# A change to a kernel

A Trainium2 kernel in Tile. Each change is traced through the code before it is run; then its result is given, and at the end why.

## The inputs

From the reference program:

~~~python
D_MODEL = 1024
BATCH = 1
SEQ = 1024
DEPTH = 1
HEAD_DIM = 64
N_Q_HEADS = 8
N_KV_HEADS = 2
WINDOW = 128
ATT_BLOCK = 128
N_BUCKETS = 32
MAX_DISTANCE = 128
REC_HEADS = 4
REC_KEY_DIM = 128
REC_VAL_DIM = 128
REC_CHUNK = 64
D_FF = 2816
PLE_DIM = 256
EPS = 1e-6
ATT_Q_W = N_Q_HEADS * HEAD_DIM
ATT_KV_W = N_KV_HEADS * HEAD_DIM
REC_K_W = REC_HEADS * REC_KEY_DIM
REC_V_W = REC_HEADS * REC_VAL_DIM
IN_W = ATT_Q_W + 2 * ATT_KV_W + 2 * REC_K_W + 2 * REC_V_W + 2 * D_MODEL
kernel_name = "hybrid_swa_hgrn2_macaron_block"
_drawn_inputs = setup_inputs
def setup_inputs(seed: int = 0) -> dict:
    key = jax.random.key(seed)
    ks = jax.random.split(key, 24)
    f32 = jnp.float32
    def nrm(k, shape, scale):
        return jax.random.normal(k, shape, f32) * scale
    def gain(k, shape):
        return 1.0 + 0.05 * jax.random.normal(k, shape, f32)
    return {
        "x": nrm(ks[0], (BATCH, SEQ, D_MODEL), 1.0),
        "p": nrm(ks[1], (DEPTH, BATCH, SEQ, PLE_DIM), 1.0),
        "rel_bias": nrm(ks[2], (N_BUCKETS, N_Q_HEADS), 0.5),
        "lb_param": nrm(ks[3], (DEPTH + 1, REC_K_W), 1.0),
        "norm_ffn1": gain(ks[4], (DEPTH, D_MODEL)),
        "w_ffn1_in": nrm(ks[5], (DEPTH, D_MODEL, 2 * D_FF), D_MODEL ** -0.5),
        "w_ffn1_out": nrm(ks[6], (DEPTH, D_FF, D_MODEL), D_FF ** -0.5),
        "norm_mix": gain(ks[7], (DEPTH, D_MODEL)),
        "w_in": nrm(ks[8], (DEPTH, D_MODEL, IN_W), D_MODEL ** -0.5),
        "attn_sinks": nrm(ks[9], (DEPTH, N_Q_HEADS), 1.0),
        "rec_norm": gain(ks[10], (DEPTH, REC_VAL_DIM)),
        "w_att_proj": nrm(ks[11], (DEPTH, ATT_Q_W, D_MODEL), ATT_Q_W ** -0.5),
        "w_rec_proj": nrm(ks[12], (DEPTH, REC_V_W, D_MODEL), REC_V_W ** -0.5),
        "w_out": nrm(ks[13], (DEPTH, D_MODEL, D_MODEL), D_MODEL ** -0.5),
        "norm_ffn2": gain(ks[14], (DEPTH, D_MODEL)),
        "w_ffn2_in": nrm(ks[15], (DEPTH, D_MODEL, 2 * D_FF), D_MODEL ** -0.5),
        "w_ffn2_out": nrm(ks[16], (DEPTH, D_FF, D_MODEL), D_FF ** -0.5),
        "norm_ple": gain(ks[17], (DEPTH, D_MODEL)),
        "w_ple_gate": nrm(ks[18], (DEPTH, D_MODEL, D_MODEL), D_MODEL ** -0.5),
        "w_ple_proj": nrm(ks[19], (DEPTH, PLE_DIM, D_MODEL), PLE_DIM ** -0.5),
        "norm_final": gain(ks[20], (D_MODEL,)),
    }
def setup_inputs(seed=0):
    import zlib
    import numpy as np
    out = dict(_drawn_inputs(seed))
    spreads = {}
    factors = {'norm_ffn1': 2.678,
     'attn_sinks': 8.0,
     'rec_norm': 3.9,
     'norm_ffn2': 3.284,
     'norm_ple': 54.312,
     'rel_bias': 3.733}
    for name, (base, spread) in spreads.items():
        noise = np.random.default_rng([zlib.crc32(name.encode()), seed]).standard_normal(out[name].shape)
        drawn = base * np.exp(spread * noise) if base else spread * noise
        out[name] = __import__('jax').numpy.asarray(drawn.astype(out[name].dtype))
    for name, factor in factors.items():
        out[name] = (out[name] * factor).astype(out[name].dtype)
    return out
~~~

## The kernel

This version passes the check below. Parts that the changes do not touch are left out, as marked.

~~~python
from contextlib import ExitStack
import concourse.bass as bass
import concourse.tile as tile
from concourse import bass_utils, mybir
from concourse._compat import with_exitstack
F32 = mybir.dt.float32
F32R = mybir.dt.float32r
I32 = mybir.dt.int32
AF = mybir.ActivationFunctionType
ALU = mybir.AluOpType
AX = mybir.AxisListType
P = 128
T = 1024
HB = 512
D = 1024
DC = D // P
DFF = 2816
FC = DFF // P
# ... lines 19 to 23 left out
NB = T // P
HALVES = (slice(0, HB), slice(HB, T))
R_FFN1, R_MIX, R_FFN2, R_PLE, R_FINAL, R_LB0, R_LB1, R_REC = 0, 8, 16, 24, 32, 40, 44, 48
N_ROWS = 49
class InOrder:
    def __init__(self, tc, engine):
        self.tc, self.engine = tc, engine
# ... lines 31 to 35 left out
class Engines:
    def __init__(self, tc):
        self.tensor, self.sync, self.gpsimd = tc.nc.tensor, tc.nc.sync, tc.nc.gpsimd
        self.scalar, self.vector = InOrder(tc, tc.nc.scalar), InOrder(tc, tc.nc.vector)
@with_exitstack
def kernel_body(ctx: ExitStack, tc: tile.TileContext, x, p, rel_bias, lb_param, norm_ffn1, w_ffn1_in,
                      w_ffn1_out, norm_mix, w_in, attn_sinks, rec_norm, w_att_proj, w_rec_proj, w_out,
                      norm_ffn2, w_ffn2_in, w_ffn2_out, norm_ple, w_ple_gate, w_ple_proj, norm_final,
                      c_ident, c_onehot, c_negrow, c_levels, out):
    nc = Engines(tc)
# ... lines 46 to 51 stand in the diff
    dram = ctx.enter_context(tc.tile_pool(name="dram", bufs=1, space=bass.MemoryType.DRAM))
    def blk(dt=F32, name="blk"):
        return blk_pool.tile([P, T], dt, name=name, tag="blk")
    def scr(name="scr"):
        return scr_pool.tile([P, HB], F32, name=name, tag="scr")
    def bank():
        return psum.tile([P, HB], F32, name="ps", tag="ps")
    def f32(t):
        return t.bitcast(F32)
    ident = const.tile([P, P], F32, name="ident")
    nc.sync.dma_start(ident, c_ident)
    levels = const.tile([P, 320], I32, name="levels")
    warm = const.tile([P, 1], F32, name="warm")
    nc.vector.memset(warm, 0.0)
    nc.scalar.activation(warm, warm, AF.Silu)
    def split(src, dt_hi, dt_lo, hi_eng=None, lo_eng=None):
# ... lines 68 to 73 stand in the diff
        return lambda raw: nc.sync.dma_start(raw.rearrange("p (k c) -> p k c", c=P), cols(*a, **kw))
    def load_aq(i):
        def load(raw):
            rv = raw.rearrange("p (k j c) -> p k j c", j=2, c=64)
            for j in range(2):
                nc.sync.dma_start(rv[:, :, j, :], cols(w_in[0], C_AQ + (4 * j + i) * 64, 64))
        return load
    def load_att_proj(c):
        def load(raw):
            for j in range(2):
                nc.sync.dma_start(
                    raw[64 * j:64 * j + 64, :].rearrange("p (k c) -> p k c", c=P),
                    w_att_proj[0, 256 * j:256 * j + 256, c * P:(c + 1) * P].rearrange("(k p) c -> p k c", p=64))
# ... lines 87 to 96 stand in the diff
    HEAD = (("ri", C_RI), ("rf", C_RF), ("rq", C_RQ), ("rg", C_RG))
    GATES = [f"g{n}{c}" for c in range(DC) for n in "ab"]
    MIX = ["av", "ak", "aq0", "aq1", *GATES[0:3], "aq2", *GATES[3:6], "aq3"]
    MIX += [f"{n}{hh}" for hh in range(4) for n, _ in HEAD] + GATES[6:]
    def plan_mix():
        c0 = {f"{n}{hh}": c + hh * P for hh in range(4) for n, c in HEAD}
        c0.update({f"g{n}{c}": (C_GA, C_GB)["ab".index(n)] + c * P for c in range(DC) for n in "ab"})
        c0.update({"av": C_AV, "ak": C_AK})
        for key in MIX:
            yield key, DC, load_aq(int(key[2])) if key[:2] == "aq" else load_cols(w_in[0], c0[key])
# ... lines 107 to 113 stand in the diff
            for c in range(DC):
# ... lines 115 to 152 stand in the diff
        return (wh, xs[k][0]), (wh, xs[k][1]), (wl, xs[k][0])
    side = []
    def side_step():
        if side:
            side[0][0] -= 1
            if side[0][0] == 0:
                side.pop(0)[1]()
    def gemm_steps(w, kc, xs, ps):
        for k in range(kc):
            for n, (wk, xk) in enumerate(passes(w, k, xs)):
                for b in range(2):
                    nc.tensor.matmul(ps[b], wk, xk[:, HALVES[b]], start=(k == 0 and n == 0),
# ... lines 165 to 170 stand in the diff
        for _ in gemm_steps(w, kc, xs, ps):
            pass
        return ps
    def sums(acc, nt=NB):
        v = small.tile([P, nt], F32, name="st_v", tag="st_v")
        for t0 in range(0, nt, 4):
            n = min(4, nt - t0)
            ps = bank()
            for t in range(n):
                nc.tensor.transpose(ps[:, t * P:(t + 1) * P], acc[:, (t0 + t) * P:(t0 + t + 1) * P], ident)
            nc.vector.tensor_reduce(v[:, t0:t0 + n], ps[:, 0:n * P].rearrange("p (t q) -> p t q", q=P), AX.X,
                                    ALU.add)
        return v
    def rsqrt_steps(v, n_feat, nt=NB):
        nc.vector.tensor_scalar(v, v, 1.0 / n_feat, EPS, ALU.mult, ALU.add)
        bits = small.tile([P, nt], I32, name="st_b", tag="st_b")
        nc.vector.tensor_scalar(bits, v.bitcast(I32), -0.5, 1597463007.0, ALU.mult, ALU.add)
        r = bits.bitcast(F32)
        nc.vector.tensor_scalar_mul(v, v, -0.5)
        for _ in range(3):
            yield
# ... lines 192 to 195 left out
            nc.vector.scalar_tensor_tensor(rn, r2, 1.5, r, ALU.add, ALU.mult)
            r = rn
        return r
    def rsqrt(v, n_feat, nt=NB):
        steps = rsqrt_steps(v, n_feat, nt)
        while True:
            try:
                next(steps)
            except StopIteration as e:
                return e.value
    def stats(acc, n_feat, nt=NB):
        return rsqrt(sums(acc, nt), n_feat, nt)
    def bcast(r, name):
        rb = blk(name=name)
        for b in range(2):
            ps = bank()
            for t in range(4):
                nc.tensor.transpose(ps[:, t * P:(t + 1) * P], r[:, 4 * b + t:4 * b + t + 1].to_broadcast([P, P]),
                                    ident)
            nc.scalar.copy(rb[:, HALVES[b]], ps)
        return rb
    R = {}
    def stats_later(acc, first_at=5, then=3):
        def first():
            R["r"] = stats(acc, D)
        def second():
            R["rstd"] = bcast(R["r"], "rstd")
        R.pop("rstd", None)
        side.extend([[first_at, first], [then, second]])
    def add_square(acc, h, c):
        if c == 0:
            nc.scalar.activation(acc, h, AF.Square)
        else:
            for b, sl in enumerate(HALVES):
                sq = scr("sq")
                nc.scalar.activation(sq, h[:, sl], AF.Square)
                (nc.vector if b and c == DC - 1 else nc.gpsimd).tensor_add(acc[:, sl], acc[:, sl], sq)
    def prep(h, gcol, name):
        hi = blk(F32R, name + "h")
        lo = blk(F32R, name + "l")
        for sl in HALVES:
            nc.scalar.activation(hi[:, sl], h[:, sl], AF.Copy, scale=gcol)
        for sl in HALVES:
            nc.vector.scalar_tensor_tensor(lo[:, sl], h[:, sl], gcol, f32(hi)[:, sl], ALU.mult, ALU.subtract)
# ... lines 240 to 256 stand in the diff
    nc.sync.dma_start(rows[R_LB0:R_LB0 + 8, :], lb_param.rearrange("l (c q) -> (l c) q", q=P))
    nc.sync.dma_start(rows[R_REC:R_REC + 1, :], rec_norm)
    nc.sync.dma_start(levels, c_levels)
    rel_t = const.tile([32, 8], F32, name="rel_t")
    nc.sync.dma_start(rel_t, rel_bias)
    onehot = blk(name="onehot")
    nc.sync.dma_start(onehot[0:32, 0:384], c_onehot)
    nc.sync.dma_start(onehot[0:8, 384:768], c_negrow)
    sinks = const.tile([P, 8], F32, name="sinks")
    nc.sync.dma_start(sinks, attn_sinks.to_broadcast([P, 8]))
    pcol = const.tile([P, N_ROWS], F32, name="pcol")
    def gain(r, c):
        return pcol[:, r + c:r + c + 1]
# ... lines 270 to 312 stand in the diff
        nc.vector.tensor_copy(pcol[:, DC:], ps[:, DC:N_ROWS])
    lb = const.tile([P, 4], F32, name="lb")
    lb1 = const.tile([P, 4], F32, name="lb1")
    reld = dram.tile([8, P * 384], F32, name="reld")
    def parameters():
        small_params()
        ps = bank()
        nc.tensor.matmul(ps[0:8, 0:384], rel_t, onehot[0:32, 0:384], start=True, stop=True)
        relrow = small.tile([8, 384], F32, name="relrow", bufs=1)
# ... lines 322 to 324 left out
        lbm = small.tile([P, 4], F32, name="lbm", bufs=1)
        nc.vector.tensor_max(lbm, pcol[:, R_LB0:R_LB0 + 4], pcol[:, R_LB1:R_LB1 + 4])
        lbe = small.tile([P, 2, 4], F32, name="lbe", bufs=1)
        for j, r in enumerate((R_LB0, R_LB1)):
            nc.vector.tensor_sub(lbe[:, j, :], pcol[:, r:r + 4], lbm)
        nc.scalar.activation(lbe, lbe, AF.Exp)
        lbs = small.tile([P, 4], F32, name="lbs", bufs=1)
        nc.vector.tensor_add(lbs, lbe[:, 0, :], lbe[:, 1, :])
# ... lines 333 to 400 stand in the diff
    def proj_task(key):
        w = weights(key)
        ps = [bank(), bank()]
        yield from gemm_steps(w, DC, xg, ps)
        deferred.append(lambda: projected(key, ps))
    def projected(key, ps):
        if key in GATES:
            j, c = "ab".index(key[1]), int(key[2:])
            for b, sl in enumerate(HALVES):
                o = scr("gl")
                nc.vector.tensor_mul(o, ps[b], R["rstd"][:, sl])
                nc.sync.dma_start(gspill[j, c, :, sl], o)
        elif key[:2] in ("aq", "ak"):
            o = [[blk(F32R, key) for _ in range(1 if key[1] == "q" else 2)] for _ in range(2)]
            for b, sl in enumerate(HALVES):
                t = scr("qk")
                nc.vector.tensor_mul(t, ps[b], R["rstd"][:, sl])
                for j in range(2):
                    (stack_q if key[1] == "q" else stack_k)(t, o[j], j, sl)
            tasks[key] = o
        else:
            o = blk(name=key)
            for b, sl in enumerate(HALVES):
                nc.vector.tensor_mul(o[:, sl], ps[b], R["rstd"][:, sl])
            tasks[key] = o
    def rows_of(j):
        return slice(64 * j, 64 * j + 64), slice(64 - 64 * j, 128 - 64 * j)
    def stack_q(t, o, j, sl):
        own, other = rows_of(j)
        nc.scalar.copy(o[0][own, sl], t[own, :])
        nc.vector.tensor_sub(o[0][other, sl], t[own, :], f32(o[0])[own, sl])
    def stack_k(t, o, j, sl):
        own, other = rows_of(j)
        nc.scalar.copy(o[0][own, sl], t[own, :])
        nc.scalar.copy(o[0][other, sl], t[own, :])
        nc.vector.tensor_sub(o[1][own, sl], t[own, :], f32(o[0])[own, sl])
        nc.vector.tensor_sub(o[1][other, sl], t[own, :], f32(o[0])[own, sl])
    def pump(n):
        while n and queue:
            try:
                next(queue[0])
                n -= 1
            except StopIteration:
                queue.pop(0)
    def need(name):
        while name not in tasks:
            if not queue:
                flush()
            pump(1)
        return tasks.pop(name)
    def to_tok(src, name):
# ... lines 452 to 462 left out
    for j in range(2):
        src = bass.AP(reld.tensor, reld.offset + j * 4 * P * 384 + 127, [[383, P], [P * 384, 4], [1, 256]])
# ... lines 465 to 470 left out
    def attention(i, u, q, dst):
# ... lines 472 to 474 left out
        for j in range(2):
# ... lines 476 to 486 left out
            if n0 == 0:
                nc.vector.memset(sv[:, j, 0, 0:P], NEG)
                nc.vector.scalar_tensor_tensor(sv[:, j, 0, P:], pv[:, 0, P:], ATT_SCALE, bj[:, P:],
                                               ALU.mult, ALU.add)
                nc.vector.scalar_tensor_tensor(sv[:, j, 1, :], pv[:, 1, :], ATT_SCALE, bj, ALU.mult, ALU.add)
            else:
                nc.vector.scalar_tensor_tensor(
                    sv[:, j], pv, ATT_SCALE, bj.rearrange("p (o k) -> p o k", o=1).to_broadcast([P, 2, 256]),
                    ALU.mult, ALU.add)
# ... lines 496 to 504 left out
        for j in range(2):
            for m in range(2):
                nc.scalar.activation(sv[:, j, m, :], sv[:, j, m, :], AF.Exp, bias=nm4[:, j, m:m + 1],
                                     accum_out=den[:, j, m:m + 1])
# ... lines 509 to 511 left out
        nc.vector.tensor_tensor(
            out=s.rearrange("p (a k) -> p a k", k=256), in0=s.rearrange("p (a k) -> p a k", k=256),
            in1=den.rearrange("p j (n o) -> p (j n) o", o=1).to_broadcast([P, 4, 256]), op=ALU.mult)
        yield
        sts = []
        for j in range(2):
            pt = bank()
            for a in range(4):
                if n0 == 0 and a == 0:
                    continue
                nc.tensor.transpose(pt[:, a * P:(a + 1) * P], s[:, (4 * j + a) * P:(4 * j + a + 1) * P], ident)
            a0 = P if n0 == 0 else 0
            st = scr("pT")
            nc.scalar.copy(st[:, a0:], pt[:, a0:])
            sts.append(st)
        yield
        po = bank()
        for j in range(2):
            st = sts[j]
            for m in range(2):
                n = n0 + m
                ks = [kb for kb in range(2) if n - 1 + kb >= 0]
                for kb in ks:
                    nc.tensor.matmul(po[64 * j:64 * j + 64, m * P:(m + 1) * P],
                                     av[:, (n - 1 + kb) * P + 64 * j:(n - 1 + kb) * P + 64 * j + 64],
# ... lines 537 to 547 stand in the diff
        if step < 16:
            i, u = divmod(step, 4)
            if u == 0:
                q = aq.pop(0) if i == 0 else need(f"aq{i}")
                o = blk(name="att")
                outs.append(o)
            units.append(attention(i, u, q, o))
            next(units[step])
            pump(2)
        if 1 <= step <= 16:
            next(units[step - 1])
            pump(2)
        if step >= 2:
            next(units[step - 2], None)
            pump(2)
    def hgrn(hh):
# ... lines 564 to 567 left out
        k = blk(name="rk")
        for sl in HALVES:
            nc.scalar.activation(f[:, sl], f[:, sl], AF.Sigmoid)
            nc.vector.tensor_scalar(f[:, sl], f[:, sl], lb1[:, hh:hh + 1], lb[:, hh:hh + 1], ALU.mult, ALU.add)
            nc.vector.tensor_scalar(k[:, sl], f[:, sl], -1.0, 1.0, ALU.mult, ALU.add)
        nc.scalar.activation(rg, rg, AF.Sigmoid)
        yield
        vtok = to_tok(vT, "ri")
        yield
        at = blk(name="at")
        for b in range(2):
            ps = bank()
            for t in range(4):
                cs = slice((4 * b + t) * P, (4 * b + t + 1) * P)
                nc.tensor.matmul(ps[:, t * P:(t + 1) * P], k[:, cs], q[:, cs], start=True, stop=True)
            nc.vector.tensor_tensor(
                out=at[:, HALVES[b]].rearrange("p (c t) -> p c t", t=P), in0=ps.rearrange("p (c t) -> p c t", t=P),
                in1=ident.rearrange("p (o t) -> p o t", o=1).to_broadcast([P, 4, P]), op=ALU.mult)
        def upper(x, b):
            return x.rearrange("p (n x b) -> p n x b", x=2, b=b)[:, :, 1, :]
        def fold(x, b, side, factor):
            n = T // b // 2
            v = x.rearrange("p (n x b) -> p n x b", x=2, b=b)[:, :, side, :]
            w = factor[:, 0:2 * n].rearrange("p (n x) -> p n x", x=2)[:, :, 1 - side:2 - side]
            (nc.gpsimd if side else nc.vector).tensor_tensor(out=v, in0=v, in1=w.to_broadcast([P, n, b]), op=ALU.mult)
        def double(factor, n):
            fn = decays[:, T - 2 * n:T - n]
            v = factor[:, 0:2 * n].rearrange("p (n x) -> p n x", x=2)
            nc.vector.tensor_tensor(out=fn.rearrange("p (n x) -> p n x", x=1), in0=v[:, :, 0:1],
                                    in1=v[:, :, 1:2], op=ALU.mult)
# ... lines 598 to 627 left out
        def two_levels(b):
            tiles = [blk(name="q48") for _ in range(2)]
            F[2 * b] = double(F[b], T // b // 2)
            def part(i, g):
                return tiles[i][:, 0:768].rearrange("p (s g u) -> p s g u", g=3, u=32)[:, :, g, :]
# ... lines 633 to 681 left out
        ps = bank()
# ... lines 683 to 690 left out
        qs, ks = q, k
# ... lines 692 to 708 left out
        for b in range(2):
            ps = bank()
            for t in range(4):
                c = 4 * b + t
                cs = slice(c * P, (c + 1) * P)
# ... lines 714 to 716 left out
            nc.scalar.copy(o[:, HALVES[b]], ps)
        sq = blk(name="rsq")
        nc.scalar.activation(sq, o, AF.Square)
        yield
        r = stats(sq, P)
        yield
        yield
        rr = bcast(r, "rrstd")
        nc.gpsimd.tensor_mul(rg, rg, rr)
        nc.vector.scalar_tensor_tensor(o, o, gain(R_REC, 0), rg, ALU.mult, ALU.mult)
        recs.append(o)
    recs = []
    for hh in range(4):
        for _ in hgrn(hh):
            pump(2)
    atts = [split_blk(a, "as") for a in outs]
    recs = [split_blk(a, "rs") for a in recs]
    while queue:
        pump(1)
    def load_gates(c):
        g = [blk(name="gate") for _ in range(2)]
# ... lines 738 to 740 left out
    flush()
    ms = []
    gts = [load_gates(0), load_gates(1)]
    def merge(pa, pb, g):
        mh, ml = blk(F32R, "mh"), blk(F32R, "ml")
# ... lines 746 to 748 left out
        for b, sl in enumerate(HALVES):
# ... lines 750 to 752 left out
        for b, sl in enumerate(HALVES):
            nc.scalar.copy(mh[:, sl], ga[:, sl])
        for b, sl in enumerate(HALVES):
            nc.vector.tensor_sub(ml[:, sl], ga[:, sl], f32(mh)[:, sl])
        ms.append((mh, ml))
    for c in range(DC):
        if c + 2 < DC:
            gts.append(load_gates(c + 2))
        pa = gemm(f"pa{c}", 4, atts)
# ... lines 762 to 788 stand in the diff
        nc.sync.dma_start(prow[c].rearrange("p (t q) -> p t q", q=P),
                          p[0, 0, :, c * P:(c + 1) * P].rearrange("(t p) q -> p t q", p=P))
    wpraw = [blk(name="wpraw") for _ in range(2)]
    for k in range(2):
        nc.sync.dma_start(wpraw[k], w_ple_proj[0, k * P:(k + 1) * P, :])
    wps, pt, orow = [], [], {}
    def embed():
        for k in range(2):
            wps.append(split_blk(wpraw[k], "wp"))
        for j in range(2):
            ph, pl = blk(F32R, "ph"), blk(F32R, "pl")
            for b, sl in enumerate(HALVES):
                ps = bank()
                for t in range(4):
                    nc.tensor.transpose(ps[:, t * P:(t + 1) * P],
                                        prow[j][:, (4 * b + t) * P:(4 * b + t + 1) * P], ident)
                split(ps, ph[:, sl], pl[:, sl])
            pt.append((ph, pl))
    def product(w, kc, xs, sl):
        ps = bank()[:, 0:sl.stop - sl.start]
        for k in range(kc):
            for n, (wk, xk) in enumerate(passes(w, k, xs)):
                nc.tensor.matmul(ps, wk, xk[:, sl], start=(k == 0 and n == 0), stop=(k == kc - 1 and n == 2))
            side_step()
        return ps
    def turn(c, t0, n, hg):
        ps = bank()
        for t in range(n):
            nc.tensor.transpose(ps[:, t * P:(t + 1) * P], hg[:, t * P:(t + 1) * P], ident)
        for t in range(n):
            (nc.scalar.copy if t % 2 else nc.vector.tensor_copy)(
                orow[t0 + t][c // 4][:, c % 4 * P:(c % 4 + 1) * P], ps[:, t * P:(t + 1) * P])
    def final(t0, n, acc):
        v = sums(acc, n)
        yield
        r = yield from rsqrt_steps(v, D, n)
        for t in range(n):
            yield
            o = orow.pop(t0 + t)
            nc.scalar.activation(o[0], o[0], AF.Copy, scale=r[:, t:t + 1])
            nc.vector.tensor_scalar_mul(o[1], o[1], r[:, t:t + 1])
            for b, sl in enumerate(HALVES):
                nc.sync.dma_start(out[0, (t0 + t) * P:(t0 + t + 1) * P, sl], o[b])
    class Unit:
        def __init__(self, c, t0, n, acc, key, fetch):
            self.c, self.t0, self.n, self.acc, self.key, self.fetch = c, t0, n, acc, key, fetch
            self.sl, self.width = slice(t0 * P, (t0 + n) * P), n * P
        def gate(self):
            if self.key not in ws:
                ws[self.key] = weights(self.key)
            self.pg = product(ws[self.key], DC, xg, self.sl)
        def proj(self):
            c = self.c
            self.pp = bank()[:, 0:self.width]
            for k in range(2):
                for i, (j, m) in enumerate(((0, 0), (0, 1), (1, 0))):
                    nc.tensor.matmul(self.pp, wps[k][j][:, c * P:(c + 1) * P], pt[k][m][:, self.sl],
                                     start=(k + i == 0), stop=(k + i == 3))
        def add(self, meanwhile=lambda: None):
            c, acc = self.c, self.acc
            h = hT[c][:, self.sl]
            g = scr("g")[:, 0:self.width]
            nc.vector.tensor_mul(g, self.pg, R["rstd"][:, self.sl])
# ... lines 852 to 856 left out
            self.hg = scr("hg")[:, 0:self.width]
            sq = acc if c == 0 else scr("sq")[:, 0:self.width]
            nc.scalar.activation(sq, h, AF.Square)
            if c == DC - 1:
                nc.vector.tensor_scalar_mul(self.hg, h, gain(R_FINAL, c))
            else:
                nc.scalar.activation(self.hg, h, AF.Copy, scale=gain(R_FINAL, c))
            meanwhile()
            if c == DC - 1:
                nc.vector.tensor_add(acc, acc, sq)
            elif c:
                nc.gpsimd.tensor_add(acc, acc, sq)
        def end(self):
            if self.c == 0:
                for t in range(self.n):
                    if self.t0:
                        orow[self.t0 + t] = [hT[2 * (self.t0 - 4 + t) + b][:, 0:HB] for b in range(2)]
                    else:
                        o = blk(name="orow")
                        orow[t] = [o[:, sl] for sl in HALVES]
            turn(self.c, self.t0, self.n, self.hg)
            if self.c == DC - 1:
                finals.append(final(self.t0, self.n, self.acc))
# ... lines 880 to 886 stand in the diff
        us.append(Unit(c, 4 + 2 * g, 2, fa[1][:, 2 * g * P:(2 * g + 2) * P], keys[DC + c],
                       keys[DC + c + 1] if g == 0 and c < DC - 1 else None))
    finals = []
    def finish(wait=False):
        for f in finals:
            for _ in f:
                if not wait:
                    break
    for i, u in enumerate(us[:-1]):
        u.gate()
# ... lines 897 to 904 left out
        if u.fetch:
            ws[u.fetch] = weights(u.fetch)
    us[-2].proj()
    us[-2].add()
    side.append([4, lambda: (us[-3].end(), finish(), finish())])
    us[-1].gate()
# ... lines 911 to 919 left out
def _constants():
    import numpy as np
    ident = np.eye(P, dtype=np.float32)
# ... lines 923 to 925 left out
    bucket = np.where(n < 16, n, np.minimum(large, 31))
    valid = (dist >= 0) & (dist < 128)
    onehot = ((np.arange(32)[:, None] == bucket[None, :]) & valid[None, :]).astype(np.float32)
    negrow = np.broadcast_to(np.where(valid, 0.0, NEG).astype(np.float32), (8, 384))
    s = np.arange(P)[:, None]
    lev = []
    def mask(width, b, low):
        u = np.arange(width).reshape(-1, 2, b)[:, 1, :].reshape(-1)[None, :]
        lev.append(((s % width) // (2 * b) == u // (2 * b)) & low)
# ... lines 935 to 942 left out
def kernel(**inputs):
# ... lines 944 to 950 left out
    for name, a in [(n, inputs[n]) for n in _INS] + _constants():
        a = _np.ascontiguousarray(a)
        arrays[f"in_{name}_dram"] = a
        args.append(nc.dram_tensor(f"in_{name}_dram", a.shape, _mybir.dt.from_np(a.dtype),
                                   kind="ExternalInput").ap())
    args.append(nc.dram_tensor("out_0_dram", (1, T, D), F32, kind="ExternalOutput").ap())
# ... lines 957 to 960 left out
~~~

## The check

Each version is built for the chip and then run in the instruction-level simulator with its race detector on. The run must end, and the outputs must be finite and agree with the reference within bounds. A version can fail by a data race, a semaphore race, a deadlock, NaN or inf, wrong values, a read of memory that it has not written, or a refusal by the build. The simulator fills memory that was never written with NaN and refuses most reads of bytes that still belong to an earlier tile. Tile gives a tile its slot at its first write; tiles of one tag take their slots in the order in which the code first writes them, while other ready work may be reordered; a deadlock over slots is found when the kernel is built.

## Change 1, to the kernel above

~~~diff
--- before.py
+++ after.py
@@ -46,6 +46,7 @@
     const = ctx.enter_context(tc.tile_pool(name="const", bufs=1))
     blk_pool = ctx.enter_context(tc.tile_pool(name="blk", bufs=38))
     stage = ctx.enter_context(tc.tile_pool(name="stage", bufs=3))
+    wpool = ctx.enter_context(tc.tile_pool(name="wpool", bufs=7))
     scr_pool = ctx.enter_context(tc.tile_pool(name="scr", bufs=5))
     small = ctx.enter_context(tc.tile_pool(name="small", bufs=3))
     psum = ctx.enter_context(tc.tile_pool(name="psum", bufs=8, space=bass.MemoryType.PSUM))
@@ -68,6 +69,7 @@
         (hi_eng or nc.scalar.copy)(dt_hi, src)
         (lo_eng or nc.vector).tensor_sub(dt_lo, src, f32(dt_hi))
     GROUPS = (6, 6, 5, 5)
+    PAIRED = (0, 4, 1, 5, 2, 6, 3, 7)
     def cols(w, c, n=P, k0=0, kc=DC):
         return w[k0 * P:(k0 + kc) * P, c:c + n].rearrange("(k p) c -> p k c", p=P)
     def load_cols(*a, **kw):
@@ -87,10 +89,10 @@
         return load
     def plan_ffn(n, w_up, w_down):
         f0 = 0
+        for f in range(FC):
+            yield f"gate{n}.{f}", DC, load_cols(w_up, f * P)
+            yield f"up{n}.{f}", DC, load_cols(w_up, DFF + f * P)
         for gn in GROUPS:
-            for f in range(f0, f0 + gn):
-                yield f"gate{n}.{f}", DC, load_cols(w_up, f * P)
-                yield f"up{n}.{f}", DC, load_cols(w_up, DFF + f * P)
             for c in range(DC):
                 yield f"down{n}.{f0}.{c}", gn, load_cols(w_down, c * P, P, f0, gn)
             f0 += gn
@@ -107,7 +109,7 @@
         for c in range(DC):
             yield f"pa{c}", 4, load_att_proj(c)
             yield f"pb{c}", 4, load_cols(w_rec_proj[0], c * P, P, 0, 4)
-        for c in range(DC):
+        for c in PAIRED:
             yield f"out{c}", DC, load_cols(w_out[0], c * P)
     def plan_ple():
         for r in range(2):
@@ -115,38 +117,80 @@
                 yield f"ple{r}.{c}", DC, load_cols(w_ple_gate[0], c * P)
     plan = [*plan_ffn(1, w_ffn1_in[0], w_ffn1_out[0]), *plan_mix(), *plan_ffn(2, w_ffn2_in[0], w_ffn2_out[0]),
             *plan_ple()]
-    raws, ready = [], []
-    def load_next():
-        i = len(raws)
-        if i < len(plan):
+    raws, items, where = [], [], {}
+    for r, (key, _, _) in enumerate(plan):
+        if key[:2] != "up":
+            where[key] = len(items)
+            items.append((r, key[:4] == "gate"))
+    prepared = [{} for _ in items]
+    done = [0, 0]
+    def load_to(r):
+        while len(raws) < min(r, len(plan)):
+            i = len(raws)
             raw = stage.tile([P, plan[i][1] * P], F32, name="wraw", tag="wraw")
             plan[i][2](raw)
             raws.append(raw)
-    def split_next():
-        i = len(ready)
-        if i < len(plan):
-            n = plan[i][1] * P
-            hi = stage.tile([P, n], F32R, name="whi", tag="whi")
-            lo = stage.tile([P, n], F32R, name="wlo", tag="wlo")
-            split(raws[i], hi, lo, lo_eng=nc.gpsimd if plan[i][0][:3] == "ple" else None)
-            raws[i] = None
-            ready.append((hi, lo))
-    taken = []
+    def parts(src, n, lo_eng=None):
+        hi = wpool.tile([P, n], F32R, name="whi", tag="w")
+        lo = wpool.tile([P, n], F32R, name="wlo", tag="w")
+        split(src, hi, lo, lo_eng=lo_eng)
+        return [(hi[:, i:i + HB], lo[:, i:i + HB]) for i in range(0, n, HB)] if n == T else (hi, lo)
+    def columns_step(i, r):
+        load_to(r + 3)
+        n = plan[r][1] * P
+        hi = wpool.tile([P, n], F32R, name="whi", tag="w")
+        lo = wpool.tile([P, n], F32R, name="wlo", tag="w")
+        split(raws[r], hi, lo, lo_eng=nc.gpsimd if plan[r][0][:3] == "ple" else None)
+        raws[r] = None
+        prepared[i]["w"] = hi, lo
+    def halves_step(i, r, step):
+        w = prepared[i]
+        if step == 1:
+            load_to(r + 3)
+            w["A11"], w["A12"] = parts(raws[r], T)
+        elif step == 2:
+            s = blk(name="wsum")
+            w["s"] = s
+            nc.vector.tensor_add(s[:, 0:HB], raws[r + 1][:, 0:HB], raws[r + 1][:, HB:T])
+            nc.vector.tensor_sub(s[:, HB:T], s[:, 0:HB], raws[r][:, 0:HB])
+            w["S1"], w["S2"] = parts(s, T)
+        elif step == 3:
+            s = blk(name="wsum")
+            nc.vector.tensor_sub(s[:, 0:HB], raws[r][:, 0:HB], raws[r + 1][:, 0:HB])
+            nc.vector.tensor_sub(s[:, HB:T], raws[r][:, HB:T], w.pop("s")[:, HB:T])
+            w["S3"], w["S4"] = parts(s, T)
+            raws[r] = None
+            load_to(r + 4)
+        else:
+            t = wpool.tile([P, T], F32R, name="whl", tag="w")
+            split(raws[r + 1][:, HB:T], t[:, 0:HB], t[:, HB:T])
+            w["A22"] = t[:, 0:HB], t[:, HB:T]
+            raws[r + 1] = None
+            load_to(r + 5)
+    def ensure(i, step=1):
+        while done < [min(i, len(items) - 1), step] and done[0] < len(items):
+            k, n = done
+            r, halves = items[k]
+            if n == (4 if halves else 1):
+                if k == len(items) - 1:
+                    return
+                done[:] = [k + 1, 0]
+                continue
+            if halves:
+                halves_step(k, r, n + 1)
+            else:
+                columns_step(k, r)
+            done[1] = n + 1
     deferred = []
     def flush():
         while deferred:
             deferred.pop(0)()
     def weights(key):
-        i = len(taken)
-        assert plan[i][0] == key, (plan[i][0], key)
-        taken.append(key)
-        while len(raws) < min(i + 3, len(plan)):
-            load_next()
-        while len(ready) < min(i + 2, len(plan)):
-            split_next()
-        w, ready[i] = ready[i], None
+        i = where[key]
+        ensure(i)
+        ensure(i + 1)
         flush()
-        return w
+        return prepared[i].pop("w")
     def passes(w, k, xs):
         wh = w[0][:, k * P:(k + 1) * P]
         wl = w[1][:, k * P:(k + 1) * P]
@@ -165,6 +209,88 @@
                                      stop=(k == kc - 1 and n == 2))
             side_step()
             yield
+    def product7(key, right, post, before={}):
+        i = where[key]
+        w = prepared[i]
+        def step(n):
+            for f in before.get(n, ()):
+                f()
+        def prod(ps, left, rt, first=True):
+            wh, wl = w.pop(left)
+            for k in range(4):
+                xh, xl = right[k][rt]
+                ks = slice(k * P, (k + 1) * P)
+                for n, (a, b) in enumerate(((wh, xh), (wh, xl), (wl, xh))):
+                    nc.tensor.matmul(ps, a[:, ks], b, start=first and k + n == 0, stop=k == 3 and n == 2,
+                                     skip_group_check=not first)
+                side_step()
+        ensure(i, 2)
+        step(1)
+        a = bank()
+        prod(a, "A11", "B11")
+        flush()
+        ensure(i, 3)
+        step(2)
+        b = bank()
+        prod(b, "S2", "T2")
+        p1 = scr("p1")
+        nc.scalar.copy(p1, a)
+        step(3)
+        e = bank()
+        prod(e, "S1", "T1")
+        u2 = scr("u2")
+        nc.vector.tensor_add(u2, b, p1)
+        ensure(i, 4)
+        step(4)
+        prod(a, "A12", "B21", first=False)
+        u4 = scr("u4")
+        nc.vector.tensor_add(u4, e, u2)
+        ensure(i + 1, 1)
+        step(5)
+        g = bank()
+        prod(g, "S3", "T3")
+        post.c11(a)
+        step(6)
+        f = bank()
+        prod(f, "S4", "B22")
+        post.c22(g, u4)
+        ensure(i + 1, 2)
+        step(7)
+        prod(g, "A22", "T4", first=False)
+        post.c12(f, u4)
+        deferred.append(lambda: post.c21(g, u2))
+    class Halves:
+        def __init__(self, be, bo):
+            self.be, self.bo, self.t = be, bo, {}
+        def parts(self, src, a, b):
+            hi, lo = blk(F32R, "xh"), blk(F32R, "xl")
+            split(src, hi, lo)
+            self.t[a], self.t[b] = [(hi[:, sl], lo[:, sl]) for sl in HALVES]
+        def raw(self):
+            t = blk(F32R, "xhl")
+            split(self.be[:, 0:HB], t[:, 0:HB], t[:, HB:T])
+            self.t["B11"] = t[:, 0:HB], t[:, HB:T]
+        def sums(self, eng):
+            be, bo = self.be, self.bo
+            self.t13, self.t24 = t13, t24 = blk(name="xsum"), blk(name="xsum")
+            eng.tensor_sub(t13[:, 0:HB], be[:, HB:T], be[:, 0:HB])
+            eng.tensor_sub(t13[:, HB:T], bo[:, HB:T], be[:, HB:T])
+            eng.tensor_add(t24[:, 0:HB], t13[:, HB:T], be[:, 0:HB])
+            eng.tensor_sub(t24[:, HB:T], bo[:, 0:HB], t24[:, 0:HB])
+        def p24(self):
+            self.parts(self.t24, "T2", "T4")
+        def p13(self):
+            self.parts(self.t13, "T1", "T3")
+        def odd(self):
+            self.parts(self.bo, "B21", "B22")
+        def all(self, eng):
+            self.raw()
+            self.sums(eng)
+            self.p24()
+            self.p13()
+            self.odd()
+        def __getitem__(self, n):
+            return self.t[n]
     def gemm(key, kc, xs):
         w = weights(key)
         ps = [bank(), bank()]
@@ -240,17 +366,13 @@
         return hi, lo
     rows = const.tile([64, P], F32, name="rows")
     nc.sync.dma_start(rows[R_FFN1:R_FFN1 + DC, :], norm_ffn1.rearrange("o (c q) -> (o c) q", q=P))
-    def load_x(c):
-        r = blk(name="xcol")
-        for b in range(2):
-            nc.sync.dma_start(r[:, HALVES[b]].rearrange("p (t q) -> p t q", q=P),
-                              x[0, HALVES[b], c * P:(c + 1) * P].rearrange("(t p) q -> p t q", p=P))
-        return r
-    xcol = []
-    for c in range(DC):
-        xcol.append(load_x(c))
-        if c < 2:
-            load_next()
+    xrow = []
+    for t in range(NB):
+        r = blk(name="xrow")
+        nc.sync.dma_start(r, x[0, t * P:(t + 1) * P, :])
+        xrow.append(r)
+        if t == 3:
+            load_to(2)
     for r0, src in ((R_MIX, norm_mix), (R_FFN2, norm_ffn2), (R_PLE, norm_ple)):
         nc.sync.dma_start(rows[r0:r0 + DC, :], src.rearrange("o (c q) -> (o c) q", q=P))
     nc.sync.dma_start(rows[R_FINAL:R_FINAL + DC, :], norm_final.rearrange("(c q) -> c q", q=P))
@@ -270,43 +392,41 @@
     ps = bank()
     nc.tensor.transpose(ps[:, 0:DC], rows[0:DC, :], ident[0:DC, 0:DC])
     nc.vector.tensor_copy(pcol[:, 0:DC], ps[:, 0:DC])
-    hT = []
-    acc = blk(name="acc")
-    xg = []
+    hspill = dram.tile([DC, P, T], F32, name="hspill")
+    aspill = dram.tile([2, FC, P, T], F32, name="aspill")
+    xv = const.tile([P, NB], F32, name="xv")
+    xe = []
     def take_x(c):
         h = blk(name="hT")
-        hi = blk(F32R, "xgh")
-        lo = blk(F32R, "xgl")
-        ps = [bank(), bank()]
-        for b in range(2):
+        b_ = blk(name="xe")
+        for b, sl in enumerate(HALVES):
+            ps = bank()
             for t in range(4):
-                nc.tensor.transpose(ps[b][:, t * P:(t + 1) * P],
-                                    xcol[c][:, (4 * b + t) * P:(4 * b + t + 1) * P], ident)
-        for b, sl in enumerate(HALVES):
-            nc.scalar.activation(hi[:, sl], ps[b], AF.Copy, scale=gain(R_FFN1, c))
-        for b, sl in enumerate(HALVES):
-            nc.vector.scalar_tensor_tensor(lo[:, sl], ps[b], gain(R_FFN1, c), f32(hi)[:, sl], ALU.mult, ALU.subtract)
-        hT.append(h)
-        xg.append((hi, lo))
-        return c, h, ps
-    def keep_x(c, h, ps):
-        sq = [acc[:, sl] if c == 0 else scr("sq") for sl in HALVES]
-        for b, sl in enumerate(HALVES):
-            nc.vector.tensor_copy(h[:, sl], ps[b])
-            nc.scalar.activation(sq[b], ps[b], AF.Square)
-            if c:
-                nc.gpsimd.tensor_add(acc[:, sl], acc[:, sl], sq[b])
-    kept = []
-    for c in range(2):
-        kept.append(take_x(c))
-        split_next()
-    for a in kept:
-        keep_x(*a)
-    def first_acc():
-        R["r"] = stats(acc, D)
+                nc.tensor.transpose(ps[:, t * P:(t + 1) * P], xrow[4 * b + t][:, c * P:(c + 1) * P], ident)
+            nc.scalar.copy(h[:, sl], ps)
+            nc.vector.tensor_scalar_mul(b_[:, sl], h[:, sl], gain(R_FFN1, c))
+        nc.sync.dma_start(hspill[c], h)
+        return b_
+    ensure(0, 1)
+    xt = []
+    for j in range(4):
+        xt.append(Halves(take_x(j), take_x(j + 4)))
+        xt[j].raw()
+        xt[j].sums(nc.gpsimd)
+    ensure(0, 2)
+    for j in range(4):
+        xt[j].p24()
+    def squares():
+        for t in range(NB):
+            sq = blk(name="sq")
+            nc.scalar.activation(sq, xrow[t], AF.Square, accum_out=xv[:, t:t + 1])
     def first_rstd():
-        R["rstd"] = bcast(R["r"], "rstd")
-    side.extend([[20, first_acc], [3, first_rstd]])
+        R["rstd"] = bcast(rsqrt(xv, D), "rstd")
+    first_before = {
+        2: [lambda j=j: xt[j].p13() for j in range(4)],
+        3: [lambda j=j: xt[j].odd() for j in range(4)] + [squares],
+        5: [first_rstd],
+    }
     def small_params():
         ps = bank()
         nc.tensor.transpose(ps[:, 0:N_ROWS], rows[0:N_ROWS, :], ident[0:N_ROWS, 0:N_ROWS])
@@ -333,68 +453,84 @@
         nc.vector.reciprocal(lbs, lbs)
         nc.vector.tensor_mul(lb, lbe[:, 0, :], lbs)
         nc.vector.tensor_scalar(lb1, lb, -1.0, 1.0, ALU.mult, ALU.add)
-    side.append([30, parameters])
-    def activate(waiting, gs):
-        while waiting:
-            pg, pu = waiting.pop(0)
-            gh, gl = blk(F32R, "gh"), blk(F32R, "gl")
-            a, u = [scr("a"), scr("a")], [scr("u"), scr("u")]
-            for b, sl in enumerate(HALVES):
-                nc.vector.tensor_mul(a[b], pg[b], R["rstd"][:, sl])
-                nc.scalar.activation(a[b], a[b], AF.Silu)
-            for b, sl in enumerate(HALVES):
-                nc.vector.tensor_mul(u[b], pu[b], R["rstd"][:, sl])
-                nc.gpsimd.tensor_mul(a[b], a[b], u[b])
-            for b, sl in enumerate(HALVES):
-                nc.scalar.copy(gh[:, sl], a[b])
-            for b, sl in enumerate(HALVES):
-                nc.vector.tensor_sub(gl[:, sl], a[b], f32(gh)[:, sl])
-            gs.append((gh, gl))
-    def swiglu(n, hT, xg, next_row, after):
+    side.append([40, parameters])
+    class Gated:
+        def __init__(self, n, f):
+            self.n, self.f = n, f
+            self.g, self.u = blk(name="a"), blk(name="u")
+        def silu(self, sl):
+            nc.scalar.activation(self.g[:, sl], self.g[:, sl], AF.Silu)
+        def c11(self, a):
+            sl = HALVES[0]
+            nc.vector.tensor_mul(self.g[:, sl], a, R["rstd"][:, sl])
+            self.silu(sl)
+        def c22(self, g, u4):
+            nc.vector.tensor_add(self.u[:, HALVES[1]], g, u4)
+        def c12(self, f, u4):
+            sl = HALVES[1]
+            nc.vector.tensor_add(self.g[:, sl], f, u4)
+            nc.vector.tensor_mul(self.g[:, sl], self.g[:, sl], R["rstd"][:, sl])
+            self.silu(sl)
+        def c21(self, g, u2):
+            nc.vector.tensor_add(self.u[:, HALVES[0]], g, u2)
+            nc.gpsimd.tensor_mul(self.u, self.u, R["rstd"])
+            nc.gpsimd.tensor_mul(self.g, self.g, self.u)
+            nc.sync.dma_start(aspill[self.n - 1, self.f], self.g)
+    def swiglu(n, xt, next_row, after, before):
+        araw, gs = {}, {}
+        def fetch(f):
+            araw[f] = blk(name="araw")
+            nc.sync.dma_start(araw[f], aspill[n - 1, f])
+        def part(f):
+            gs[f] = split_blk(araw.pop(f), "g")
+        last = {3: [lambda: fetch(0), lambda: fetch(1)], 6: [lambda: part(0), lambda: fetch(2), lambda: fetch(3)],
+                7: [lambda: part(1), lambda: fetch(4)]}
+        for f in range(FC):
+            product7(f"gate{n}.{f}", xt, Gated(n, f), before if f == 0 else last if f == FC - 1 else {})
+        hT = []
+        nxt = []
+        for f in (2, 3, 4):
+            part(f)
+        fetch(5)
+        part(5)
+        for c in range(DC):
+            h = blk(name="hT")
+            nc.sync.dma_start(h, hspill[c])
+            hT.append(h)
         f0 = 0
-        nxt = []
-        acc = None
         for gi, gn in enumerate(GROUPS):
-            gs, waiting = [], []
-            for f in range(f0, f0 + gn):
-                start = not taken
-                if start:
-                    wg, wu = ready
-                    taken.extend(p[0] for p in plan[0:2])
-                    pg, pu = [bank(), bank()], [bank(), bank()]
-                    steps = gemm_steps(wg, DC, xg, pg), gemm_steps(wu, DC, xg, pu)
-                    for c in range(DC):
-                        for st in steps:
-                            next(st)
-                        if c + 2 < DC:
-                            keep_x(*take_x(c + 2))
-                    while len(raws) < 4:
-                        load_next()
-                    split_next()
-                else:
-                    pg = gemm(f"gate{n}.{f}", DC, xg)
-                    pu = gemm(f"up{n}.{f}", DC, xg)
-                waiting.append((pg, pu))
-                if "rstd" in R:
-                    deferred.append(lambda w=waiting, g=gs: activate(w, g))
-            def down(c, ps, last=gi == len(GROUPS) - 1):
+            final = gi == len(GROUPS) - 1
+            def down(c, ps, final=final):
                 for b, sl in enumerate(HALVES):
                     nc.vector.scalar_tensor_tensor(hT[c][:, sl], ps[b], 0.5, hT[c][:, sl], ALU.mult, ALU.add)
-                if last:
+                if final:
                     nxt.append(prep(hT[c], gain(next_row, c), "xg"))
                     add_square(acc, hT[c], c)
-                    after(c)
-            if gi == len(GROUPS) - 1:
+                    after(c, hT[c])
+            if final:
                 acc = blk(name="acc")
+            f1 = f0 + gn
             for c in range(DC):
-                ps = gemm(f"down{n}.{f0}.{c}", gn, gs)
+                if not final and c == 0:
+                    fetch(f1)
+                ps = gemm(f"down{n}.{f0}.{c}", gn, [gs[f] for f in range(f0, f1)])
                 deferred.append(lambda c=c, ps=ps: down(c, ps))
-            f0 += gn
-        return nxt, acc
-    hspill = dram.tile([DC, P, T], F32, name="hspill")
-    def spill(c):
-        nc.sync.dma_start(hspill[c], hT[c])
-    xg, acc = swiglu(1, hT, xg, R_MIX, spill)
+                if not final and c < GROUPS[gi + 1]:
+                    if c + 1 < GROUPS[gi + 1]:
+                        fetch(f1 + c + 1)
+                    part(f1 + c)
+            for f in range(f0, f1):
+                del gs[f]
+            f0 = f1
+        return hT, nxt, acc
+    def split_blk(src, name):
+        hi, lo = blk(F32R, name + "h"), blk(F32R, name + "l")
+        for sl in HALVES:
+            split(src[:, sl], hi[:, sl], lo[:, sl])
+        return hi, lo
+    def spill(c, h):
+        nc.sync.dma_start(hspill[c], h)
+    _, xg, acc = swiglu(1, xt, R_MIX, spill, first_before)
     stats_later(acc)
     tasks = {}
     queue = []
@@ -537,11 +673,6 @@
                                      st[:, (2 * m + kb) * P:(2 * m + kb + 1) * P],
                                      start=(kb == ks[0]), stop=(kb == 1))
         nc.scalar.copy(dst[:, n0 * P:(n0 + 2) * P], po[:, 0:2 * P])
-    def split_blk(src, name):
-        hi, lo = blk(F32R, name + "h"), blk(F32R, name + "l")
-        for sl in HALVES:
-            split(src[:, sl], hi[:, sl], lo[:, sl])
-        return hi, lo
     units = []
     outs = []
     for step in range(16 + 2):
@@ -762,27 +893,32 @@
         pb = gemm(f"pb{c}", 4, recs)
         deferred.append(lambda a=(pa, pb, gts[c]): merge(*a))
     acc = blk(name="acc")
-    xg = []
+    xe, xt = {}, {}
     def residual(c, h, ps):
         for b, sl in enumerate(HALVES):
             nc.vector.tensor_add(h[:, sl], ps[b], h[:, sl])
-        xg.append(prep(h, gain(R_FFN2, c), "xg"))
-        add_square(acc, h, c)
+        e = xe[c] = blk(name="xe")
+        nc.scalar.activation(e, h, AF.Copy, scale=gain(R_FFN2, c))
+        add_square(acc, h, PAIRED.index(c))
         nc.sync.dma_start(hspill[c], h)
-    for c in range(DC):
+        if c >= 4:
+            j = c - 4
+            xt[j] = Halves(xe.pop(j), xe.pop(c))
+            if j < 1:
+                xt[j].all(nc.vector)
+            else:
+                xt[j].raw()
+    for c in PAIRED:
         h = blk(name="hT")
         nc.sync.dma_start(h, hspill[c])
         ps = gemm(f"out{c}", DC, ms)
         deferred.append(lambda a=(c, h, ps): residual(*a))
-    stats_later(acc)
-    hT = []
-    def reload():
-        for c in range(DC):
-            h = blk(name="hT")
-            nc.sync.dma_start(h, hspill[c])
-            hT.append(h)
-    side.append([8, reload])
-    xg, acc = swiglu(2, hT, xg, R_PLE, lambda c: None)
+    flush()
+    side.extend([[1, lambda: R.update(r=stats(acc, D))], [4, lambda: R.update(rstd=bcast(R["r"], "rstd"))]])
+    hT, xg, acc = swiglu(2, xt, R_PLE, lambda c, h: None, {
+        1: [lambda j=j: (xt[j].sums(nc.vector), xt[j].p24()) for j in range(1, 4)],
+        2: [lambda j=j: xt[j].p13() for j in range(1, 4)],
+        3: [lambda j=j: xt[j].odd() for j in range(1, 4)]})
     stats_later(acc, 9, 6)
     prow = [blk(name="prow") for _ in range(2)]
     for c in range(2):
@@ -880,7 +1016,8 @@
     ws = {}
     us = []
     keys = [f"ple{r}.{c}" for r in range(2) for c in range(DC)]
-    fa = [scr_pool.tile([P, HB], F32, name="facc", tag="facc", bufs=2) for _ in range(2)]
+    facc = blk(name="facc")
+    fa = [facc[:, sl] for sl in HALVES]
     for c in range(DC):
         us.append(Unit(c, 0, 4, fa[0], keys[c], keys[c + 1]))
     for c, g in [(c, g) for c in range(DC - 2) for g in range(2)] + [(6, 0), (7, 0), (6, 1), (7, 1)]:
~~~

### Trace

1. Hunks in order.
- New pool `wpool`, bufs=7, tag "w"; `whi`/`wlo` leave `stage`.
- `PAIRED` order for the `out{c}` weights and the residual loop.
- `plan_ffn`: all gate/up pairs, then all down blocks.
- `items`, `ensure`, `halves_step`, `columns_step` replace `load_next`/`split_next`.
- `product7` (seven products, banks a, b, e, g, f) and `Halves` (tag "blk").
- x loaded as eight `xrow` row blocks; `take_x` spills `hT`; `squares` writes `xv`.
- `Gated`, new `swiglu`, DRAM `aspill`; `split_blk` moved up.
- `residual` builds `xe`, `xt`; `reload` removed.
- `facc` moves from `scr_pool` to one "blk" tile.

2. SBUF per partition. Before: blk 38×4 = 152 KiB, stage three tags ×3×4 = 36, scr 5×2 = 10, facc 2×2 = 4; sum 202. After: 152 + wraw 12 + wpool 7×4 = 28 + scr 10; sum 202. Only `xv` (32 bytes) is added. The pool total is unchanged.

3. Algebra. With A11, A12 the gate halves and A21, A22 the up halves: S1 = A21+A22, S2 = S1−A11, S3 = A11−A21, S4 = A12−S2; T1 = B12−B11, `t13[:, HB:T]` = B22−B12 = T3, T2 = T3+B11, T4 = B21−T2. Bank a: A11·B11 + A12·B21 = C11. u2 = S2·T2 + P1, u4 = S1·T1 + u2. C12 = S4·B22 + u4. C22 = S3·T3 + u4. Bank g after step 7: S3·T3 + A22·T4; plus u2 gives C21, the sign of T4 being folded in. The weight k-blocks 0–3 pair with `take_x(j)`, 4–7 with `take_x(j+4)`. The four quadrants are right.

4. Reopened banks. `prod(a, "A12", "B21", first=False)` accumulates after `nc.scalar.copy(p1, a)`. The Trainium skill, PSUM page, states that `last_mm` leaves the written-bits set and a synchronised read mid-group is allowed. Bank a is one full-bank tile, so no other `start` clears it. Same for g after `c22`. Accumulation holds.

5. wraw (3 slots) and "w" (7 slots), item 0. `load_to(2)`, then step 1 `load_to(3)`: raws 0, 1, 2. Step 3 reads raw 0 last, then `load_to(4)`; step 4 reads raw 1 last, then `load_to(5)`. Raws fit. "w": step 1 two tiles, step 2 two, step 3 two, step 4 one: 7. `ensure(i + 1, 1)` needs two more after prod 4; the A11/A12 pair is free after prod 4, S1/S2 after prod 3. This closes provided the products can run, which depends on the "blk" count.

6. "blk" slots (38) in the prologue, counted in write order. Is there room for all `Halves` tiles while `xrow` is alive?
- `xrow` 0–7: 8 live. Readers: the transposes, and last `nc.scalar.activation(sq, xrow[t], AF.Square, accum_out=...)` in `squares`.
- `onehot`: 1 live; read in `parameters`, queued with `side.append([40, parameters])`. `side_step` runs 4 times per prod, 28 per `product7`, so step 40 falls at the end of prod 3 of f=1. Total 9.
- Per j: two `hT` (freed after the spill DMA), `be`, `bo`, `xhl`, `t13`, `t24`. `be` frees after `raw` and `sums`. Lasting per j: `bo`, `xhl`, `t13`, `t24` = 4, so 16. Total 25.
- `ensure(0, 2)`: `wsum` s1, kept until step 3. 26.
- `p24` ×4: each adds 2 and frees `t24`: net +4, 30.
- `Gated`: `g`, `u` are first written at `c11`/`c22`, no slot yet.
- `ensure(i, 3)`: s2 written, s1 and s2 freed after their splits. 29.
- `p13` ×4: net +1 each; j=3 peaks at 32+2 = 34, ends at 33.
- `odd` ×4: 33 → 34 → 35 → 36; j=3 takes 38 at peak, frees `bo`, ends at 37.
- `squares`: sq 0 takes slot 38. It has no reader, so it frees after its write, with xrow 0. Then the count falls to 29 after t=7.
The peak is exactly 38 of 38, and each freeing reader (`tensor_sub` in `split`, reading `bo`) depends on tiles already slotted. It fits with no margin.

7. Steady state of FFN1: xt holds 4×(1+2+2+2) = 28, `rstd` 1, `onehot` 1 early, `g`/`u` of two trips up to 4, `wsum` up to 2: 36. Trip f=21: 28+1, previous `g` freed after `flush`; step 3 fetches 2; `g`, `u` 2; by step 6 the `xhl` tiles (4) are free after prod 1, T1/T3 tiles (8) after prod 5. Step 6 adds 2+2−1, step 7 adds 2+1−1. Under 38. Down phase: gs 12, hT 8, next group up to 12 plus araw 2, rstd free: group 0 at c=5 holds 12+12+8 = 32, +1 araw. Final group: gs 10, hT 8, acc 1, nxt 16: 35. All within 38.

8. DRAM reads. `fetch(0..4)` read `aspill[n-1, 0..4]`, stored long before. f=21 is stored in deferred `c21`, flushed by `weights` in `gemm("down.0.0")`; its fetch is in group 2 (f0=12, f1=17, c=3 fetches 21). `ensure(i + 1, 2)` on the first down item advances to the next item with `done = [k+1, 0]`, then stops since that exceeds `[i+1, 2]`; `weights` then prepares it. Written before read.

9. `R["rstd"]`. FFN1: `first_rstd` at step 5 precedes `c11`. `xv[:, t]` is the token row sum, the layout `bcast` expects; all 8 columns are written by `squares`. FFN2: `side` entries fire at steps 1 and 5 (prod 2), before `c11`; whether `side` is empty by then rests on counts already drained through MIX's many gemm steps. `acc` is complete through `flush()`. `add_square(acc, h, PAIRED.index(c))` overwrites at c=0, the first trip.

10. `down(c, ps, final=final)` binds at definition, but `lambda c=c, ps=ps: down(c, ps)` looks up `down` at flush. The c=7 lambda of group 2 is flushed in group 3's first `gemm`, after `down` is redefined with final=True. Does this misfire? The passing code has the same late lookup with `last`, so the constant must be checked: there, group 3 began with gate gemms, whose `weights` flushed before `def down`. In the new code `def down` and `acc = blk(...)` come first, then `gemm` flushes. So group 2's c=7 runs the final version: `nxt.append(prep(hT[7], ...))`, `add_square(acc, hT[7], 7)`.

11. That call has c=7≠0, so it runs `tensor_add(acc[:, sl], acc[:, sl], sq)` on the new `acc`, which nothing has written; the writing `activation(acc, h, AF.Square)` comes only at c=0 of group 3, flushed one gemm later. The add is the tile's first access and reads a slot holding an earlier "blk" tile's bytes, which the simulator refuses. Independently, `nxt` gains a ninth entry at index 0, shifting `xg` against the weight k-blocks: wrong values later. The extra 2 tiles give 37 slots, plus leftovers of group 2 that free after its gemms; no deadlock.

12. Ranking. The read of unwritten `acc` is certain on every schedule and comes in FFN1, before the shifted `xg` reaches any output. A slot deadlock at the 38-of-38 peak is possible only if the count is off. The forecast is a refused read of another tile's data.

Verdict before the run: it reads memory that it has not written, or goes out of bounds (chance of passing: 3 in 100).

### Result

The version read memory that it had not written, or went out of bounds.

~~~text
RuntimeError: Attempt to read data for sbuf tensor acc_4573 (id: 600) accessed memory that's potentially conflicting with
  - gh_3655 (line 55, id: 509)
~~~

## Trying a fix

Steps 10 and 11 found this fault. The refused read of `acc_4573` (id 600) is their first `tensor_add` on the final group's unwritten `acc`; `gh_3655` (id 509, line 55) is an earlier "blk" tile from `split_blk`. Each deferred call must keep its own group's `down`.

~~~diff
--- before.py
+++ after.py
@@ -515,5 +515,5 @@
                     fetch(f1)
                 ps = gemm(f"down{n}.{f0}.{c}", gn, [gs[f] for f in range(f0, f1)])
-                deferred.append(lambda c=c, ps=ps: down(c, ps))
+                deferred.append(lambda c=c, ps=ps, down=down: down(c, ps))
                 if not final and c < GROUPS[gi + 1]:
                     if c + 1 < GROUPS[gi + 1]:
~~~

Group 2's c=7 call now runs with its own `final=False`, so `acc` is first written by the Square of c=0 and `nxt` gets eight entries in order. No tile or byte is added. What remains is what the refusal hid: the later projections, FFN2 with the halves built in `residual`, and the last phase, where `facc` brings the "blk" count to about 38 of 38. The slots were already accepted by the build, so a pass is likely. Chance of passing: 85 in 100.

The patched version passed the check.

The pass confirms the one-line binding, and that nothing hidden behind the refusal fails this check: the later projections, FFN2 and the last phase all ran to values within bounds. It was not run on a chip. The patch cures the fault: group 2's c=7 call now runs its own `down`, with no wait added and no part of the change given up. It does not show how many "blk" slots were left spare.

## Why change 1 failed

The rule comes from the code: a name inside a `lambda` that is not bound as a default is looked up when `flush()` runs it, not when it is queued. The kernel before the change had the same late lookup. There each later group began with gate and up `gemm` calls, whose `weights` flushed the leftover entry before `def down`.

A chip would give wrong values too (not run): the stale sum is overwritten at c=0, and the early spill of an unfinished `hT[7]` is overwritten by group 3's own c=7 call, but the extra entry shifts `xg` against the weight blocks.

The trace in hindsight. The forecast was right, and steps 10 and 11 decided it. The run reached the simulator, so the build found no slot deadlock, which settles step 12's doubt. The patched version keeps `product7` unchanged and its values agree, which supports steps 3 and 4. Step 9's empty `side` rested partly on left-out lines.

To carry over. When a change removes or moves the calls that flush a queue of deferred closures, find the flush that runs each loop's last queued entry, and check which function and tile its free names refer to at that point.
